# A change to a kernel

A Trainium2 kernel in raw Bass. Each change is traced through the code before it is run; then its result is given, and at the end why.

## The inputs

From the reference program:

~~~python
D_MODEL = 2048
BATCH = 1
SEQ = 256
DEPTH = 1
EPS = 1e-6
HEAD_DIM = 128
GLA_HEADS = 4
GLA_DK = 64
GLA_DV = 128
GLA_GATE_RANK = 16
GLA_TAU = 16.0
GLA_CHUNK = 64
DIL_HEADS = 12
DIL_PATTERNS = ((128, 1), (512, 4), (2048, 16))
ROPE_THETA = 500000.0
ROPE_DIM = HEAD_DIM // 4
MASK_VALUE = -1e30
PEER_HEADS = 8
PEER_NKEYS = 128
PEER_NEXPERTS = PEER_NKEYS * PEER_NKEYS
PEER_QDIM = 256
PEER_TOPK = 16
PEER_TOKEN_BLOCK = 128
GLA_QK_W = GLA_HEADS * GLA_DK
GLA_V_W = GLA_HEADS * GLA_DV
DIL_W = DIL_HEADS * HEAD_DIM
MIX_W = GLA_V_W + DIL_W
IN_SPLITS = (GLA_QK_W, GLA_QK_W, GLA_V_W, GLA_GATE_RANK, GLA_GATE_RANK, GLA_V_W, DIL_W, DIL_W, DIL_W)
IN_W = sum(IN_SPLITS)
MEM_LEN = 256
MIX_W_2 = D_MODEL
LRU_W = MIX_W_2 // 4
LRU_BLOCKS = 4
LRU_CONV = 4
LRU_C = 8.0
ML_W = 3 * MIX_W_2 // 8
ML_HEADS = 4
ML_DH = ML_W // ML_HEADS
ML_QKV_BLOCK = 4
ML_CONV = 4
ML_CHUNK = 128
MO_W = MIX_W_2 - LRU_W - ML_W
MO_HEADS = 6
MO_DH = MO_W // MO_HEADS
MOBA_BLOCK = 256
XA_DH = 128
def setup_inputs(seed=0):
    out = dict(first_inputs(seed))
    for name, value in second_inputs(seed + 1).items():
        if name != "x":
            out[name + "_2"] = value
    return out
def setup_inputs(seed=0):
    import zlib
    import numpy as np
    out = dict(_drawn_inputs(seed))
    spreads = {}
    factors = {'gla_bias_f': 2.737,
     'gla_out_g': 3.418,
     'q_norm_g': 5.546,
     'k_norm_g': 5.154,
     'mix_norm_g_2': 2.759,
     'lru_conv_b_2': 2.798,
     'lru_ba_2': 23.104,
     'lru_bx_2': 8.0,
     'ml_conv_b_2': 5.744,
     'ml_bi_2': 64.0,
     'ml_norm_g_2': 8.0,
     'xa_norm_g_2': 8.0,
     'mem_norm_g_2': 8.0,
     'final_norm_g_2': 7.48}
    for name, (base, spread) in spreads.items():
        noise = np.random.default_rng([zlib.crc32(name.encode()), seed]).standard_normal(out[name].shape)
        drawn = base * np.exp(spread * noise) if base else spread * noise
        out[name] = jnp.asarray(drawn.astype(out[name].dtype))
    for name, factor in factors.items():
        out[name] = (out[name] * factor).astype(out[name].dtype)
    return out
~~~

## The kernel

This version passes the check below. Parts that the changes do not touch are left out, as marked.

~~~python
import math
from contextlib import ExitStack
import numpy as np
import concourse.bass as bass
from concourse import mybir
F32 = mybir.dt.float32
F32R = mybir.dt.float32r
U32 = mybir.dt.uint32
I32 = mybir.dt.int32
ALU = mybir.AluOpType
ACT = mybir.ActivationFunctionType
AX = mybir.AxisListType
P = 128
D = 2048
T = 256
NT = T // P
KC = D // P
EPS = 1e-6
LN_EPS = 1e-5
NEG = -1e30
GLA_H, GLA_DK, GLA_DV, GLA_RANK, GLA_CHUNK, GLA_TAU = 4, 64, 128, 16, 64, 16.0
DIL_H, HD = 12, 128
# ... lines 23 to 25 left out
PEER_H, PEER_K, PEER_TOP = 8, 128, 16
LRU_W, ML_W, MO_W = 512, 768, 768
ML_H, ML_DH, ML_C = 4, 192, P
MLC = ML_W // ML_C
MO_H, XA_H = 6, 4
# ... lines 31 to 65 left out
    return np.ascontiguousarray(b.reshape(MO_H, NT, P, T).transpose(2, 0, 1, 3), dtype=np.float32).reshape(P, -1)
def pack(parts):
    at, n = {}, 0
    for name, a in parts.items():
        at[name] = (n, a.shape[1])
        n += a.shape[1]
    return np.ascontiguousarray(np.concatenate(list(parts.values()), axis=1)), at
# ... lines 73 to 77 left out
GATE_M = 72
# ... lines 79 to 83 left out
    def take(self, *dims, parts=P):
        n = int(np.prod(dims))
        for i, ap in enumerate(self.aps):
            if self.used[i] + n <= ap.shape[1]:
                at = self.used[i]
                self.used[i] += n
                return shaped(ap[0:parts, at:at + n], *dims)
        raise ValueError(f"no room for {dims}")
class Chain:
    def __init__(self, eng, sem, count=0):
        self.eng, self.sem, self.count = eng, sem, count
    def __call__(self, ins):
        self.count += 1
        ins.then_inc(self.sem, 1)
        self.eng.wait_ge(self.sem, self.count)
class Program:
    def __init__(self, nc, ctx, ins, out, where):
        self.nc, self.ctx, self.ins, self.out, self.where = nc, ctx, ins, out, where
        self.chunks = self.used = self.groups = 0
# ... lines 103 to 118 left out
        self.sums = self.sb("sums", NT * 4 + 2)
        self.work = self.sb("work", 6144)
        self.work_r = self.rounded("work_r", 6144)
        self.banks = [ctx.enter_context(nc.psum_tensor(f"bank{i}", [P, 512], F32)) for i in range(8)]
        self.x3 = shaped(self.x[:, :], NT, D)
        self.act3 = shaped(self.act_t[:, :], KC, T)
        self.mix3 = shaped(self.mix_t[:, :], KC, T)
        self.slots = shaped(self.ring[:, :], NSLOT, SLOT)
# ... lines 127 to 138 left out
    def sb(self, name, n):
        return self.ctx.enter_context(self.nc.sbuf_tensor(name, [P, n], F32))
    def rounded(self, name, n):
        return self.nc.alloc_sbuf_tensor_at(name, [P, n], F32R, offset=self.nc.sbuf_base - 4 * n)
    def lasting_sem(self, name):
        return self.ctx.enter_context(self.nc.semaphore(name))
    def sem(self, name):
        self.stage_sems.append(self.nc.alloc_semaphore(name=name))
        return self.stage_sems[-1]
    def recycle(self):
        nums = sorted(s.num for s in self.stage_sems)
        starts = [n for n in nums if n - 1 not in nums]
        with self.nc.Block() as block:
            @block.gpsimd
            def _(pool):
# ... lines 154 to 162 left out
        at = NT * 4
        act.activation(self.sums[:, at:at + 1], self.c("ones")[:, 0:1], ACT.Sqrt)
    def load_exp(self, act):
        at = NT * 4 + 1
        act.activation(self.sums[:, at:at + 1], self.c("ones")[:, 0:1], ACT.Exp)
    def c(self, name, *dims):
        at, n = self.where[name]
        return shaped(self.const[:, at:at + n], *(dims or (n,)))
DEEP = 2
SLOTS = 16 // DEEP
PER_TICK = 4 // DEEP
AHEAD = 3
class Job:
    def __init__(self, w, kind, dest, act, m=P, keep=None, add=False, deep=None):
        self.w, self.kind, self.dest, self.act, self.m, self.add = w, kind, dest, act, m, add
        self.keep = keep or m
        self.blocks, _, _, self.cols = w.shape
        self.groups = self.cols // m if kind == "feat" else NT
        self.deep = deep or DEEP
        self.chunks = KC // self.deep
        self.add_waits = ()
        self.taken_beside = self.squared_beside = False
        self.scale = None
# ... lines 186 to 195 left out
        self.needs = []
class Stream:
    def __init__(self, k, order, banks=range(8), late_banks=None):
        self.k, self.chunks, self.taken, self.started = k, [], {}, 0
# ... lines 200 to 226 left out
    def at(self, job, b, s=0):
# ... lines 228 to 234 left out
        at = deep * (c.b * c.job.chunks + c.s if c.job.kind == "fold" else c.s)
# ... lines 236 to 238 left out
    def start(self, sp, count=SLOTS):
        for p in range(min(count, len(self.chunks))):
            self.load(sp, p)
# ... lines 242 to 255 left out
def project(k, stream, name, splits=(), upcoming=None, beside=None, junk=None):
    nc = k.nc
    beside = beside or Beside()
    chunks = stream.chunks
    act_high, act_low = k.sem(name + "_act_high"), k.sem(name + "_act_low")
    plain = lambda ap: ap.bitcast(F32)
    def high(c):
        return k.pieces_r[:, SLOTS + c.slot, 0:c.job.deep * c.job.cols]
    def low(c):
# ... lines 265 to 279 left out
    def take_out(eng, c):
        job = c.job
        for g, i in enumerate(c.banks):
# ... lines 283 to 286 left out
            else:
                src = k.banks[i][0:job.keep, 0:T] if job.kind == "feat" else k.banks[i][:, 0:job.cols]
                scale = 1.0 if job.scale is None else job.scale[:, g:g + 1]
# ... lines 290 to 295 left out
    def taken_at(p):
        last = p - AHEAD * PER_TICK + PER_TICK - 1
# ... lines 298 to 300 left out
    with nc.Block() as block:
        @block.sync
        def _(sp):
# ... lines 304 to 311 left out
        if beside.pool:
            @block.gpsimd
            def _(pool):
# ... lines 315 to 317 left out
        def _(act):
            at, rest = beside.runner(act, beside.scalar)
            for p in range(len(chunks) + AHEAD * PER_TICK):
# ... lines 321 to 330 left out
                if p < len(chunks):
                    c = chunks[p]
                    act.wait_ge(k.loaded[c.slot], 16 * (c.n // SLOTS + 1))
                    act.activation(high(c), raw(c), ACT.Copy).then_inc(k.weights_high, 1)
# ... lines 335 to 338 left out
        def _(dve):
            at, rest = beside.runner(dve, beside.vector)
            for p in range(len(chunks) + AHEAD * PER_TICK):
# ... lines 342 to 349 left out
                if p < len(chunks):
                    c = chunks[p]
                    dve.wait_ge(k.weights_high, c.n + 1)
                    dve.tensor_tensor(low(c), raw(c), plain(high(c)), ALU.subtract).then_inc(k.weights_low, 1)
# ... lines 354 to 357 left out
        def _(pe):
# ... lines 359 to 388 left out
class MixNorm:
    def __init__(self, k):
        col = lambda i: k.sums[:, i:i + 1]
        self.sum0, self.mean0, self.sd0, self.rstd0, self.half_a, self.half_b, self.sum1, self.mean1 = (col(i) for i in range(8))
        self.sd1, self.rstd1 = self.half_a, self.half_b
        self.diag = [k.h[:, 12800 + t * P:12800 + (t + 1) * P] for t in range(NT)]
        self.hi, self.lo = shaped(k.act_r[:, :], KC, T), shaped(k.mix_r[:, :], KC, T)
# ... lines 396 to 404 stand in the diff
        return act.activation(self.hi[:, kc, t * P:(t + 1) * P], self.turned_at(kc), ACT.Copy, scale=self.gain[:, kc:kc + 1])
    def take_low(self, dve, t, kc):
        at = slice(t * P, (t + 1) * P)
# ... lines 408 to 456 stand in the diff
        self.h3 = shaped(h[:, 0:NT * H_W], NT, H_W)
        self.gd_t = h[0:32, NT * H_W:NT * H_W + T]
        area = Area(h[:, NT * H_W + T:])
        self.gains = area.take(2, HD)
        self.qk_ss, self.qk_sd, self.qk_rs = (area.take(QK_BLOCKS, QK_HEADS) for _ in range(3))
# ... lines 462 to 464 left out
        self.ms1, self.sd1, self.rstd1 = (area.take(NT) for _ in range(3))
        area = Area(x[:, :])
# ... lines 467 to 470 left out
        area = Area(w[:, :])
# ... lines 472 to 475 left out
        self.turned = shaped(w[:, 0:2048], 2 * DIL_G, T)
# ... lines 477 to 480 left out
        area = Area(w[:, 5120:5632])
# ... lines 482 to 488 left out
def norm1_beside(k, mem, beside, stream, name="norm1"):
    B, gain, ins = k.banks, k.c("norm1_g"), k.ins
    x_hi, x_lo = shaped(k.mix_r[:, :], KC, T), shaped(k.act_r[:, :], KC, T)
    junk = shaped(k.h[:, 0:NT * D], NT, 4, 512)
    ident_in, const_in, x_turned, x_high, x_low, squared_act, squared_dve, own, meaned, rooted, inverted = (
        k.sem(f"{name}_{n}") for n in ("ident_in", "const_in", "x_turned", "x_high", "x_low", "squared_act", "squared_dve",
                                       "own", "meaned", "rooted", "inverted"))
    x_in = [k.sem(f"{name}_x_in{b}") for b in range(4)]
# ... lines 497 to 501 left out
    def load(sp):
        yield -AHEAD
        sp.dma_start(k.const[:, 0:FIRST_CONSTS], ins["consts"][:, 0:FIRST_CONSTS]).then_inc(ident_in, 16)
        for b in range(4):
            if b == 2:
                yield TICKS[b]
            sp.dma_start(k.x3[:, :, cols(b)], x_rows[:, :, cols(b)]).then_inc(x_in[b], 16)
# ... lines 509 to 566 left out
        stream.chunks[n].needs = [(x_low, KC // 2 * (n + 1))]
    return const_in
def gla_beside(k, mem, beside, const_in, gates_in, qk_in, v_in, r_in, name="gla"):
    ins, B = k.ins, dict(zip(range(4, 8), k.banks[4:8]))
# ... lines 571 to 574 left out
    S = lambda n: k.sem(f"{name}_{n}")
    arrived, cleared, summed = S("arrived"), S("cleared"), S("summed")
    logits, sized, exped, logged = (S(n) for n in ("logits", "sized", "exped", "logged"))
    la_ready, sums, tails, tails_out, exp_done, dec_done, q_done, k_done, ke_done = (S(n) for n in (
        "la_ready", "sums", "tails", "tails_out", "exp_done", "dec_done", "q_done", "k_done", "ke_done"))
    q_turned, q_out, k_turned, k_out, scores, kept, incs, states, o_done, o_sq, o_ms, o_sd, y_done, silu_done, y_turned, y_high, y_low = (
        S(n) for n in ("q_turned", "q_out", "k_turned", "k_out", "scores", "kept", "incs", "states", "o_done",
                       "o_sq", "o_ms", "o_sd", "y_done", "silu_done", "y_turned", "y_high", "y_low"))
# ... lines 583 to 623 left out
        for bank, src, turned in ((4, q_in, q_turned), (6, k_in, k_turned)):
# ... lines 625 to 727 left out
        step = Chain(dve, S("dve_own"))
# ... lines 729 to 816 left out
DIL_G = 4
# ... lines 818 to 823 left out
    arrived, squared, meaned, rooted, rotated = (k.sem(f"{name}_{n}") for n in ("arrived", "squared", "meaned", "rooted", "rotated"))
    cos, sin = k.c("cos", NT, HALF), k.c("sin", NT, HALF)
    at = lambda n: (H_QD, H_KD)[n % 2] + n // 2 * 512
# ... lines 827 to 840 left out
        step = Chain(dve, k.sem(f"{name}_own"))
# ... lines 842 to 868 left out
def dilated_beside(k, mem, beside, rotated, v_in, gla_low, in_ended, name="dilated"):
    B = dict(zip(range(4, 8), k.banks[4:8]))
    h3, turned_t, s_sb, p_sb, pt_sb, top, den = mem.h3, mem.turned, mem.s_sb, mem.p_sb, mem.pt_sb, mem.top, mem.den
    logc = k.c("logc")
    S = lambda n: k.sem(f"{name}_{n}")
    qk_turned, qk_taken, scored, biased, topped, exped, inverted, divided, turned, taken, mixed, stored, high, low = (S(n) for n in (
        "qk_turned", "qk_taken", "scored", "biased", "topped", "exped", "inverted", "divided", "turned", "taken", "mixed",
        "stored", "high", "low"))
    flat = lambda ap: ap.rearrange("p a b -> p (a b)")
    at = lambda n: (H_QD, H_KD)[n % 2] + n // 2 * 512
    GROUPS = DIL_H // DIL_G
    LAST = DIL_H - DIL_G
# ... lines 881 to 989 left out
    def scalar_exp(act):
        for h, tick in enumerate(DIL_TICKS):
# ... lines 992 to 995 left out
            for t in range(NT):
                act.activation(p_sb[:, h % 2, t, :], s_sb[:, h % 2, t, :], ACT.Exp, bias=top[:, h, t:t + 1],
                               accum_out=den[:, 0, h, t:t + 1]).then_inc(exped, 1)
# ... lines 999 to 1009 left out
def norm2_beside(k, mem, beside, stream, out1, rstd, name="norm2"):
    B, gain = k.banks, k.c("norm2_g")
    turned, taken_act, taken_dve, own, meaned, rooted, inverted = (k.sem(f"{name}_{n}") for n in (
        "turned", "taken_act", "taken_dve", "own", "meaned", "rooted", "inverted"))
    first, end = stream.at(out1, 2), len(stream.chunks)
# ... lines 1015 to 1053 left out
def first_block(k, from_act, residual, rstd):
    ins = k.ins
    mem = FirstMemory(k)
    gates = Job(ins["w_in_gates"], "feat", lambda b, g: mem.gd_t, from_act, m=GATE_M, keep=32, deep=KC // 2)
# ... lines 1058 to 1061 left out
        at = slice(n * s, n * s + n)
        return (mem.gla_hi[:, at, :], mem.gla_lo[:, at, :]) if at.start < GLA_H else (mem.out_hi(at), mem.out_lo(at))
    gla.scale = dil.scale = mem.rstd1
    out1 = Job(ins["w_out"], "tok", residual, mixed, add=True)
    order = [c for job in (gates, gla, dil) for c in job.in_order()] + out1.in_pairs()
    stream = Stream(k, order, banks=range(4), late_banks={(id(out1), 2): (4, 5), (id(out1), 3): (6, 7)})
# ... lines 1068 to 1071 left out
    last = stream.chunks[stream.at(dil, dil.blocks - 1, dil.chunks - 1)]
    low, stored = dilated_beside(k, mem, beside, rotated, [stream.out(dil, 3 * g + 2) for g in range(DIL_H // DIL_G)], gla_low,
                         (k.group_done, last.before + NT))
    x_back = k.sem("x_back")
    query_in = [k.sem(f"query_in{i}") for i in range(3)]
    keys_in, gain_in = k.sem("keys_in"), k.sem("gain_in")
    def load(sp):
# ... lines 1079 to 1081 left out
        sp.dma_start(k.x3, ins["x"].rearrange("(t p) d -> p t d", p=P)).then_inc(x_back, 16)
# ... lines 1083 to 1086 left out
        sp.dma_start(shaped(k.h[:, 8192:10240], 2 * PEER_H, PEER_K), ins["sub_keys"]).then_inc(keys_in, 16)
# ... lines 1088 to 1093 left out
        stream.chunks[stream.at(out1, 0, s)].needs = [need]
# ... lines 1095 to 1106 left out
def query_piece(k, room, kc):
    half = KC // 2
    if room < 2:
        at = k.h[:, room * 4096 + kc // half * 2048:room * 4096 + kc // half * 2048 + 2048]
    else:
        at = k.h[:, 10240:12288] if kc >= half else k.mem_kv[:, :]
    return shaped(at, half, 2 * PEER_K)
def load_query(sp, k, head, loaded):
    w = k.ins["w_query"][head] if head < PEER_H else k.ins["xa_wkv"][head - PEER_H]
    room, _ = query_room(head)
    half = KC // 2
    for kc in (0, half):
        sp.dma_start(query_piece(k, room, kc), w[:, kc:kc + half, :]).then_inc(loaded[room], 16)
def peer(k, query_in, keys_in, gain_in, rstd, norm, upcoming, name="peer"):
    nc, ins, B = k.nc, k.ins, k.banks
    UNITS, K, DEPTH = NT * PEER_H, PEER_TOP, 4
# ... lines 1123 to 1132 left out
    slots = shaped(k.ring[:, :], DEPTH, 2, D)
    mem = shaped(k.h[:, 8192:12288], NT, D)
    act_rows = shaped(k.act_t[:, :], NT, D)
    area = Area(k.work[:, :])
    staged = area.take(2, 2, PEER_K)
    later = area.take(PEER_H, 2 * PEER_K)
    rest = area.take(2, PEER_K)
    cand = area.take(2, K, K)
    hot = area.take(2, K, K)
    diag = area.take(2, P)
# ... lines 1143 to 1148 stand in the diff
    top_i = area.take(2, K).bitcast(U32)
    top_f = area.take(2, K)
    best = area.take(2, K)
    best_i = area.take(K).bitcast(U32)
    part_i = area.take(2, K).bitcast(U32)
    part_f = area.take(2, K)
    e_best = area.take(2, K)
    low, total, inv = area.take(2, 1), area.take(2, 1), area.take(2, 1)
    dots = area.take(2, K)
    gelu = area.take(2, K)
    S = lambda n: k.sem(f"{name}_{n}")
    query_done, query_out, scored, stored, staged_done = S("query_done"), S("query_out"), S("scored"), S("stored"), S("staged")
    first_query, first_out, first_scored, first_staged = (S(n) for n in ("first_query", "first_out", "first_scored", "first_staged"))
    selected, gated, gates_ready, own, act_own = (S(n) for n in ("selected", "gated", "gates_ready", "own", "act_own"))
    dotted, added, diag_ready, acc_out, gained = (S(n) for n in ("dotted", "added", "diag_ready", "acc_out", "gained"))
    mem_in, mem_squared, mem_meaned, mem_rooted, mem_own, mem_scaled, mem_turned, mem_out = (S(n) for n in (
        "mem_in", "mem_squared", "mem_meaned", "mem_rooted", "mem_own", "mem_scaled", "mem_turned", "mem_out"))
# ... lines 1166 to 1172 stand in the diff
            sp.wait_ge(gained, NT)
            load_query(sp, k, 2, query_in)
            for head in range(3, PEER_H):
                sp.wait_ge(query_done, query_before(head) + 1)
                load_query(sp, k, head, query_in)
            sp.wait_ge(scored, PEER_H)
            sp.dma_start(mem, ins["mem"].rearrange("(t p) d -> p t d", p=P)).then_inc(mem_in, 16)
            for head in range(KV0, KV1):
                sp.wait_ge(query_done, query_before(head) + 1)
# ... lines 1182 to 1189 stand in the diff
                bank = B[4 + p]
                if parts[0] == 0:
                    pe.wait_ge(*query_there(head))
# ... lines 1193 to 1214 left out
            def first_tokens(f, t, bank, part=range(KC)):
                for kc in part:
                    m = pe.matmul(bank, wq(0, kc)[:, f * PEER_K:(f + 1) * PEER_K], k.act3[:, kc, t * P:(t + 1) * P],
                                  start=kc == 0, stop=kc == KC - 1)
                return m
            def first_score(c):
                pe.wait_ge(first_out, c + 1)
# ... lines 1222 to 1234 stand in the diff
                    pe.wait_ge(stored, PEER_H)
                if g >= 4:
                    pe.wait_ge(mem_out, g - 3)
# ... lines 1238 to 1247 left out
            first_tokens(1, 0, B[5][:, 0:P], range(6, KC)).then_inc(first_query, 1)
# ... lines 1249 to 1259 left out
            for n in range(UNITS):
                for j in range(K):
                    if n < PEER_H - 2:
                        query(n + 2, n % 2, [j])
                    if n == PEER_H + 1 and j % 2 == 0:
# ... lines 1265 to 1274 stand in the diff
        def _(act):
            flat = lambda a: a.rearrange("p a b -> p (a b)")
            step = Chain(act, act_own)
            def take_query(head, p):
                act.wait_ge(query_done, head + 1)
                act.activation(flat(q_t[:, p, :, :]), B[4 + p][:, :], ACT.Copy).then_inc(query_out, 1)
            def stage(n, p):
                if n >= 2:
                    act.wait_ge(selected, n - 1)
                if n < PEER_H:
                    act.wait_ge(scored, n + 1)
                    act.activation(flat(staged[:, p, :, :]), B[6 + p][:, 0:256], ACT.Copy, scale=rstd[:, 0:1]).then_inc(staged_done, 1)
                    act.activation(later[:, n, :], B[6 + p][:, 256:512], ACT.Copy, scale=rstd[:, 1:2]).then_inc(stored, 1)
                    return
                if n == PEER_H:
                    act.wait_ge(stored, PEER_H)
                act.activation(flat(staged[:, p, :, :]), later[:, n - PEER_H, :], ACT.Copy).then_inc(staged_done, 1)
            def gate(n, p):
                act.wait_ge(selected, n + 1)
                act.activation(e_best[:, p, :], best[:, p, :], ACT.Exp, bias=low[:, p, :], accum_out=total[:, p, :]).then_inc(gated, 1)
            def weigh(n, j):
                d, p = n * K + j, n % 2
                if j == 0:
# ... lines 1298 to 1304 stand in the diff
            def take_memory(piece):
                head = KV0 + piece
# ... lines 1307 to 1311 left out
                act.activation(dst, src, ACT.Copy).then_inc(query_out, 1)
            for f in range(2):
                act.wait_ge(first_query, f + 1)
                act.activation(q_t[:, 0, f, 0:P], B[4 + f][:, 0:P], ACT.Copy).then_inc(first_out, 1)
            for c in range(2):
                act.wait_ge(first_scored, c + 1)
                act.activation(staged[:, 0, c, :], B[6 + c][:, 0:PEER_K], ACT.Copy, scale=rstd[:, 0:1]).then_inc(staged_done if c else first_staged, 1)
            act.wait_ge(query_done, 1)
            act.activation(q_t[:, 0, :, P:2 * P], shaped(B[0][:, 0:2 * P], 2, P), ACT.Copy).then_inc(query_out, 1)
            act.wait_ge(scored, 1)
            act.activation(later[:, 0, :], B[1][:, 0:2 * PEER_K], ACT.Copy, scale=rstd[:, 1:2]).then_inc(stored, 1)
            take_query(1, 1)
            gate(0, 0)
            for n in range(UNITS):
# ... lines 1326 to 1328 left out
                for j in range(K):
                    weigh(n, j)
                    if n == PEER_H - 1 and j == 4:
                        act.wait_ge(mem_in, 16)
                        for t in range(NT):
                            act.activation(act_rows[:, t, :], mem[:, t, :], ACT.Square, accum_out=mem_ms[:, t:t + 1]).then_inc(mem_squared, 1)
                    if n == PEER_H and j == 4:
                        act.wait_ge(mem_meaned, 1)
# ... lines 1337 to 1355 stand in the diff
                        act.wait_ge(mem_turned, g + 1)
                        for e in range(2):
                            kc = 2 * g + e
                            m = act.activation(k.act3[:, kc, :], B[4 + g % 4][:, e * T:(e + 1) * T], ACT.Copy,
                                               scale=k.c("mem_g")[:, kc:kc + 1])
                        m.then_inc(mem_out, 1)
                if n + 2 < PEER_H:
                    take_query(n + 2, p)
# ... lines 1364 to 1369 stand in the diff
                pool.wait_ge(selected, n + 1)
                for j in range(K):
                    d = n * K + j
# ... lines 1373 to 1381 stand in the diff
            flat = lambda a: a.rearrange("p a b -> p (a b)")
            dve.wait_ge(gain_in, 16)
            for t in range(NT):
                dve.scalar_tensor_tensor(xn[:, t, :], k.x3[:, t, :], rstd[:, t:t + 1], gain, ALU.mult, ALU.mult).then_inc(gained, 1)
            dve.wait_ge(gained, NT)
            def top16(src, values, index, rest_):
                dve.nop(nofuse=True)
                step(dve.max(values[:, 0:8], src))
                dve.nop(nofuse=True)
                dve.max_index(index[:, 0:8], values[:, 0:8], src)
                step(dve.match_replace(rest_, values[:, 0:8], src, -3.0e38))
                dve.nop(nofuse=True)
# ... lines 1394 to 1399 stand in the diff
                        dve.wait_ge(first_staged, 1)
                    else:
# ... lines 1402 to 1414 left out
                for c in range(2):
                    m = dve.tensor_tensor(hot[:, c, :, :], part_f[:, c, :].unsqueeze(2).to_broadcast([P, K, K]),
                                          k.c("iota").unsqueeze(1).to_broadcast([P, K, K]), ALU.is_equal)
                step(m)
                yield
                for c in range(2):
                    m = dve.tensor_tensor(hot[:, c, :, :], hot[:, c, :, :], top_f[:, c, :].unsqueeze(1).to_broadcast([P, K, K]),
# ... lines 1422 to 1427 stand in the diff
                dve.wait_ge(gated, n + 1)
                step(dve.reciprocal(inv[:, p, :], total[:, p, :]))
                dve.tensor_scalar(gates[:, p, :], e_best[:, p, :], inv[:, p, :], None, ALU.mult).then_inc(gates_ready, 1)
            def take_sums(t):
                dve.wait_ge(added, (t + 1) * PEER_H * K)
                for c in range(4):
                    dst = k.x3[:, t, c * 512:(c + 1) * 512]
                    dve.tensor_tensor(dst, B[c][:, :], dst, ALU.add).then_inc(acc_out, 1)
# ... lines 1436 to 1438 left out
            for n in range(UNITS):
                p, t = n % 2, n // PEER_H
                pieces = select(n + 1, 1 - p) if n + 1 < UNITS else iter(())
                for j in range(K):
# ... lines 1443 to 1448 left out
                    if n == PEER_H - 1 and j == 12:
                        dve.wait_ge(mem_squared, NT)
                        dve.tensor_scalar(mem_rstd, mem_ms, 1.0 / D, EPS, ALU.mult, ALU.add).then_inc(mem_meaned, 1)
                    if n == PEER_H and j == 12:
                        dve.wait_ge(mem_rooted, 1)
                        dve.reciprocal(mem_ms, mem_sd).then_inc(mem_own, 1)
# ... lines 1455 to 1480 stand in the diff
    for c in chunks:
        m = dve.tensor_scalar(out[:, c, :], x[:, c, :], w[:, c, TAPS - 1:TAPS], b[:, c:c + 1], ALU.mult, ALU.add)
# ... lines 1483 to 1497 left out
        area = Area(x[:, :])
        self.xc, self.gate_i, self.a, self.th = (area.take(CH, T) for _ in range(4))
        area = Area(w[:, :])
# ... lines 1501 to 1532 left out
        area = Area(w[:, 3072:])
        self.mo_s, self.mo_p, self.mo_pt = (area.take(2, NT, T) for _ in range(3))
        area = Area(h[:, S_SPARE:S_ML_U])
# ... lines 1536 to 1540 left out
def lru_beside(k, mem, beside, x_in, z_in, spilled, sums_out, name="lru"):
    ins, B = k.ins, k.banks[4:8]
# ... lines 1543 to 1550 left out
    S = lambda n: k.sem(f"{name}_{n}")
    arrived, own, e_asked, e_done, conv_done, gates_in, gates_out, dec_done, exps, uu, rooted, silued, done = (S(n) for n in (
# ... lines 1553 to 1560 left out
        step = Chain(dve, own)
# ... lines 1562 to 1636 left out
    at = hh * ML_DH
# ... lines 1638 to 1641 left out
def mlstm_beside(k, mem, beside, gates_in, u_in, oz_in, lru_gates_out, a_done, name="ml"):
    ins, B = k.ins, dict(zip(range(4, 8), k.banks[4:8]))
# ... lines 1644 to 1653 left out
    gates = shaped(B[7][:, 0:16], NT, 8)
    S = lambda n: k.sem(f"{name}_{n}")
    arrived, norm_in, own, turned_gates, sized, logged, lf_done, sums, diag_c, a_turned, diag_done, m_spread = (S(n) for n in (
# ... lines 1657 to 1660 left out
    kt_in, kt_out, scored, weighted, turned, taken, state_in, state_out, summed, num_out, n_done, ones_set = (S(n) for n in (
# ... lines 1662 to 1664 left out
    oz_done, meaned, squared, rooted, y_done, y_turned, y_high, y_low = (S(n) for n in (
# ... lines 1666 to 1686 left out
        step = Chain(dve, own)
# ... lines 1688 to 1713 left out
            dve.tensor_tensor(s_sb[:, t, :, :], k.c("ident").unsqueeze(1).to_broadcast([P, ML_H, P]),
                              c_row[:, t, :].unsqueeze(2).to_broadcast([P, ML_H, P]), ALU.mult).then_inc(diag_c, 1)
# ... lines 1716 to 1718 left out
        dve.tensor_scalar(diag4, k.c("ident")[0:4, 0:4], top4, None, ALU.mult).then_inc(diag_done, 1)
# ... lines 1720 to 1798 left out
        def take_sums(t):
            for b in range(2):
                dve.wait_ge(summed, 2 * t + b + 1)
                src = shaped(B[4 + b][:, 0:2 * VW], 2, VW)
                i = 4 * t + 2 * b
                dve.tensor_copy(num[:, i:i + 2, :], src[:, :, 0:ML_DH])
                m = dve.tensor_copy(den[:, t, 2 * b:2 * b + 2].unsqueeze(2), src[:, :, ML_DH:VW])
                m.then_inc(num_out, 1)
# ... lines 1807 to 1979 left out
        act.activation(size, size, ACT.Exp, scale=-1.0).then_inc(logged, 1)
# ... lines 1981 to 2033 left out
    high, low = k.sem(f"{name}_high"), k.sem(f"{name}_low")
# ... lines 2035 to 2049 left out
    ins, B = k.ins, dict(zip(range(4, 8), k.banks[4:8]))
    q, kk, zz, v, alibi = mem.mo_q, mem.mo_k, mem.mo_z, mem.mo_v, mem.alibi
    s_sb, p_sb, pt_sb, top, den = mem.mo_s, mem.mo_p, mem.mo_pt, mem.mo_top, mem.mo_den
    S = lambda n: k.sem(f"{name}_{n}")
    arrived, scored, biased, topped, exped, inverted, divided, turned, taken, mixed, silued, stored, high, low = (S(n) for n in (
        "arrived", "scored", "biased", "topped", "exped", "inverted", "divided", "turned", "taken", "mixed", "silued",
        "stored", "high", "low"))
# ... lines 2057 to 2172 left out
    area = Area(k.work[:, :])
    ms, sd, inv = area.take(NT), area.take(NT), area.take(NT)
    meaned, rooted, own, done, stored = (k.sem(f"{name}_{n}") for n in ("meaned", "rooted", "own", "done", "stored"))
# ... lines 2176 to 2208 left out
        norm = MixNorm(k)
        jobs, stream = second_stream(k, norm, from_act, residual)
# ... lines 2211 to 2216 left out
        area = Area(k.h[:, S_SPARE + 64:S_ML_U])
        self.ms, self.sd, self.scale = (area.take(NT) for _ in range(3))
# ... lines 2219 to 2221 left out
        self.junk = shaped(k.h[:, S_MO_Q + MO_H * T:S_MO_Q + MO_H * T + NT * D], NT, 4, 512)
# ... lines 2223 to 2225 left out
def memory_beside(k, room, beside, stream, out2, mem_q, mem_out, name="xa"):
    B = k.banks
    first = stream.at(mem_q, 0)
    at = lambda n: (first + n) / PER_TICK
# ... lines 2230 to 2321 left out
        def take(h):
            act.wait_ge(turned, h + 1)
            if h >= 2:
                act.wait_ge(mixed, h - 1)
            act.activation(flat(pt_sb[:, h % 2, :, :]), B[6][:, :], ACT.Copy).then_inc(taken, 1)
# ... lines 2327 to 2548 left out
def kernel(**inputs):
# ... lines 2550 to 2553 left out
    ins = {name: nc.dram_tensor(f"in_{name}_dram", a.shape, mybir.dt.from_np(a.dtype), kind="ExternalInput").ap()
# ... lines 2555 to 2559 left out
~~~

## The check

Each version is built for the chip and then run in the instruction-level simulator with its race detector on. The run must end, and the outputs must be finite and agree with the reference within bounds. A version can fail by a data race, a semaphore race, a deadlock, NaN or inf, wrong values, a read of memory that it has not written, or a refusal by the build. The simulator fills memory that was never written with NaN and refuses most reads of bytes that still belong to an earlier tile. The race detector takes semaphore waits and drains, with what follows from them, as order. Queue order serves between TensorE's matmuls and transposes, except in the row-tile case below; on another engine it does not order a compute instruction's write after an earlier compute instruction's read, whatever the distance. It also counts as data races, when nothing orders them, two engines on one PSUM bank and 32-partition quadrant, reads included; two matmuls from different row tiles of one tiling mode into one bank and quadrant; and two Pool instructions in which different Q7 cores both read or both write the same 16 partitions, the cores being counted from each operand's start partition. A wait on an engine's compute instruction covers its earlier compute instructions. Most reads of SBUF or PSUM bytes last written under another tensor's name are refused, padding included.

## Change 1, to the kernel above

~~~diff
--- before.py
+++ after.py
@@ -396,9 +396,12 @@
         self.junk = shaped(k.h[:, S_ML_OZ:S_ML_OZ + 2048], 2, 1024)
         self.gain, self.banks = k.c("mix_g"), k.banks[4:8]
     def turned_at(self, kc):
-        return self.banks[kc // 4][:, kc % 4 * P:(kc % 4 + 1) * P]
+        at = kc // 8 * 2 + kc % 2
+        return self.banks[kc % 8 // 2][:, at * P:(at + 1) * P]
+    def group(self, g):
+        return (2 * g, 2 * g + 1, 2 * g + 8, 2 * g + 9)
     def turn(self, k, pe, t, g):
-        for kc in range(4 * g, 4 * g + 4):
+        for kc in self.group(g):
             m = pe.matmul(self.turned_at(kc), k.x3[:, t, kc * P:(kc + 1) * P], self.diag[t], start=True, stop=True)
         return m
     def take_high(self, act, t, kc):
@@ -408,49 +411,37 @@
         return dve.scalar_tensor_tensor(self.lo[:, kc, at], self.turned_at(kc), self.gain[:, kc:kc + 1],
                                         self.hi[:, kc, at].bitcast(F32), ALU.mult, ALU.subtract)
 def mix_norm_beside(k, norm, beside, stream, away, spilled, name="norm_mix"):
-    half_squared, meaned, rooted, inverted, diag_ready, turned, high, low, own = (k.sem(f"{name}_{n}") for n in (
-        "half_squared", "meaned", "rooted", "inverted", "diag_ready", "turned", "high", "low", "own"))
-    half = lambda e: k.x3[:, 1, e * 1024:(e + 1) * 1024]
+    turned, high, low = (k.sem(f"{name}_{n}") for n in ("turned", "high", "low"))
     def load(sp):
         yield 0
         sp.wait_ge(turned, 4)
         sp.dma_start(away, k.x[:, :]).then_inc(spilled, 16)
     def scalar(act):
-        yield -AHEAD
-        act.activation(norm.junk[:, 0, :], half(0), ACT.Square, accum_out=norm.half_a).then_inc(half_squared, 1)
-        act.wait_ge(meaned, 1)
-        act.activation(norm.sd1, norm.mean1, ACT.Sqrt).then_inc(rooted, 1)
         yield -AHEAD + 1
         for kc in range(KC):
-            act.wait_ge(turned, kc // 4 + 1)
+            act.wait_ge(turned, kc % 8 // 2 + 1)
+            if kc >= 8:
+                act.wait_ge(low, kc // 2 * 2 - 6 + 4)
             norm.take_high(act, 1, kc).then_inc(high, 1)
     def vector(dve):
         yield -AHEAD
-        dve.tensor_tensor_reduce(norm.junk[:, 1, :], half(1), half(1), 1.0, 0.0, ALU.mult, ALU.add, norm.half_b).then_inc(own, 1)
-        dve.wait_ge(own, 1)
-        dve.wait_ge(half_squared, 1)
-        dve.tensor_tensor(norm.sum1, norm.half_a, norm.half_b, ALU.add).then_inc(own, 1)
-        dve.wait_ge(own, 2)
-        dve.tensor_scalar(norm.mean1, norm.sum1, 1.0 / D, EPS, ALU.mult, ALU.add).then_inc(meaned, 1)
-        dve.wait_ge(rooted, 1)
-        dve.reciprocal(norm.rstd1, norm.sd1).then_inc(inverted, 1)
-        dve.wait_ge(inverted, 1)
-        dve.tensor_scalar(norm.diag[1], k.c("ident"), norm.rstd1, None, ALU.mult).then_inc(diag_ready, 1)
+        for kc in range(KC - 4, KC):
+            norm.take_low(dve, 0, kc).then_inc(low, 1)
         yield -AHEAD + 1
         for kc in range(KC):
-            dve.wait_ge(high, kc // 4 * 4 + 4)
+            dve.wait_ge(high, kc // 2 * 2 + 2)
             norm.take_low(dve, 1, kc).then_inc(low, 1)
     def tensor(pe):
         yield 0
-        pe.wait_ge(diag_ready, 1)
-        for g in range(4):
+        pe.wait_ge(low, 4)
+        for g in (0, 1, 2, 3):
             norm.turn(k, pe, 1, g).then_inc(turned, 1)
     beside.load.append(load)
     beside.tensor.append(tensor)
     beside.scalar.append(scalar)
     beside.vector.append(vector)
     for n in range(2):
-        stream.chunks[n].needs = [(low, KC // 2 * (n + 1))]
+        stream.chunks[n].needs = [(low, KC // 2 * (n + 1) + 4)]
 class FirstMemory:
     def __init__(self, k):
         h, x, w = k.h, k.x, k.work
@@ -1143,6 +1134,8 @@
     coef = area.take(2, K)
     gates = area.take(2, K)
     rows = area.take(2, K).bitcast(U32)
+    ends = area.take(2, 3).bitcast(U32)
+    end_row = area.take(2)
     pair = area.take(2, K)
     mem_ms, mem_sd, mem_rstd = area.take(NT), area.take(NT), area.take(NT)
     top = area.take(2, 2, K)
@@ -1166,7 +1159,15 @@
     row_in = [S(f"row_in{i}") for i in range(DEPTH)]
     norm_squared, norm_meaned, norm_rooted, norm_inverted, norm_diag, norm_turned, norm_high, norm_low = (S(n) for n in (
         "norm_squared", "norm_meaned", "norm_rooted", "norm_inverted", "norm_diag", "norm_turned", "norm_high", "norm_low"))
-    LAST, NORM_AT = UNITS - 1, (8, 10, 12, 14)
+    up_in = [S(f"up_in{i}") for i in range(4)]
+    ended, last_coef, tail_squared, tail_meaned, tail_rooted, tail_own = (S(n) for n in (
+        "ended", "last_coef", "tail_squared", "tail_meaned", "tail_rooted", "tail_own"))
+    LAST, NORM_AT, RESIDUAL_AT = UNITS - 1, (8, 10, 12, 14), 8
+    END = UNITS * K - 2
+    halves = ins["peer_rows"].rearrange("e (a d) -> (e a) d", a=2)
+    quarters = ins["peer_rows"].rearrange("e (a d) -> (e a) d", a=4)
+    tail_sum, tail_mean, tail_sd, tail_rstd = norm.sum0, norm.mean0, norm.sd0, norm.rstd0
+    tail_parts = k.sums[:, 4:8]
     with nc.Block() as block:
         @block.sync
         def _(sp):
@@ -1182,8 +1183,10 @@
                 load_query(sp, k, head, query_in)
             for i in range(DEPTH):
                 sp.wait_ge(row_in[i], 16 * (UNITS * K // DEPTH))
-            sp.wait_ge(added, UNITS * K - 2)
-            upcoming.start(sp, SLOTS // 2)
+            for i in range(4):
+                sp.wait_ge(up_in[i], 16)
+            sp.wait_ge(added, END)
+            upcoming.start(sp)
         @block.tensor
         def _(pe):
             def query(head, p, parts, of_memory=False):
@@ -1222,13 +1225,22 @@
                 pe.matmul(B[6 + c][:, 0:PEER_K], q_t[:, 0, c, 0:P], keys[:, c, :], start=True, stop=True).then_inc(first_scored, 1)
             def add_row(n, j):
                 d = n * K + j
-                first, last = n % PEER_H == 0 and j == 0, n % PEER_H == PEER_H - 1 and j == K - 1
+                first, last = n % PEER_H == 0 and j == 0, n == PEER_H - 1 and j == K - 1
                 if first and n:
                     pe.wait_ge(acc_out, 4)
                 pe.wait_ge(diag_ready, d + 1)
                 for c in range(4):
                     m = pe.matmul(B[c][:, :], diag[:, d % 2, :], slots[:, d % DEPTH, 1, c * 512:(c + 1) * 512], start=first, stop=last)
                 m.then_inc(added, 1)
+            def add_residual(c):
+                pe.matmul(B[c][:, :], k.c("ident"), k.x3[:, 1, c * 512:(c + 1) * 512], start=False, stop=False)
+            def add_end():
+                pe.wait_ge(diag_ready, END + 1)
+                for c in range(4):
+                    if c % 2 == 0:
+                        pe.wait_ge(up_in[c // 2], 16)
+                    pe.matmul(B[c][:, :], diag[:, END % 2, :], slots[:, END % DEPTH, 1, c * 512:(c + 1) * 512],
+                              start=False, stop=True).then_inc(ended, 1)
             def turn_memory(g):
                 if g == 0:
                     pe.wait_ge(mem_scaled, NT)
@@ -1265,10 +1277,15 @@
                         turn_memory(j // 2)
                     if 0 <= n - PEER_H - 2 < KV1 - KV0:
                         query(n - 2, n % 2, [j], of_memory=True)
-                    if n == LAST and j in NORM_AT:
+                    if n == LAST - 1 and j in NORM_AT:
                         pe.wait_ge(norm_diag, 1)
                         norm.turn(k, pe, 0, NORM_AT.index(j)).then_inc(norm_turned, 1)
-                    add_row(n, j)
+                    if n * K + j < END:
+                        add_row(n, j)
+                    if n == PEER_H and RESIDUAL_AT <= j < RESIDUAL_AT + 4:
+                        add_residual(j - RESIDUAL_AT)
+                if n == LAST:
+                    add_end()
                 if n < PEER_H - 2:
                     score(n + 2, n % 2)
         @block.scalar
@@ -1298,7 +1315,11 @@
                     act.wait_ge(gates_ready, n + 1)
                 act.wait_ge(dotted, d + 1)
                 step(act.activation(gelu[:, p, j:j + 1], dots[:, p, j:j + 1], ACT.Gelu_apprx_tanh))
-                step(act.activation(coef[:, p, j:j + 1], gelu[:, p, j:j + 1], ACT.Copy, scale=gates[:, p, j:j + 1]))
+                weighed = act.activation(coef[:, p, j:j + 1], gelu[:, p, j:j + 1], ACT.Copy, scale=gates[:, p, j:j + 1])
+                if d > END:
+                    weighed.then_inc(last_coef, 1)
+                    return
+                step(weighed)
                 if d >= 2:
                     act.wait_ge(added, d - 1)
                 act.activation(diag[:, d % 2, :], k.c("ident"), ACT.Copy, scale=coef[:, p, j:j + 1]).then_inc(diag_ready, 1)
@@ -1337,19 +1358,19 @@
                         act.activation(mem_sd, mem_rstd, ACT.Sqrt).then_inc(mem_rooted, 1)
                     if j == GATE_AT and n + 1 < UNITS:
                         gate(n + 1, 1 - p)
-                    if n == LAST and j == 1:
+                    if n == LAST - 1 and j == 1:
                         act.wait_ge(acc_out, 4)
                         act.activation(act_rows[:, 0, :], k.x3[:, 0, :], ACT.Square, accum_out=norm.sum0).then_inc(norm_squared, 1)
-                    if n == LAST and j == 3:
+                    if n == LAST - 1 and j == 3:
                         act.wait_ge(norm_meaned, 1)
                         act.activation(norm.sd0, norm.mean0, ACT.Sqrt).then_inc(norm_rooted, 1)
-                    if n == LAST and j == 6:
+                    if n == LAST - 1 and j == 6:
                         act.wait_ge(norm_inverted, 1)
                         act.activation(norm.diag[0], k.c("ident"), ACT.Copy, scale=norm.rstd0).then_inc(norm_diag, 1)
-                    if n == LAST and j - 1 in NORM_AT:
+                    if n == LAST - 1 and j - 1 in NORM_AT:
                         g = NORM_AT.index(j - 1)
                         act.wait_ge(norm_turned, g + 1)
-                        for kc in range(4 * g, 4 * g + 4):
+                        for kc in norm.group(g):
                             norm.take_high(act, 0, kc).then_inc(norm_high, 1)
                     if n == PEER_H + 1 and j % 2 == 1:
                         g = j // 2
@@ -1364,6 +1385,12 @@
                 if 0 <= n - PEER_H - 2 < KV1 - KV0:
                     take_memory(n - PEER_H - 2)
             k.load_sqrt(act)
+            for c in range(4):
+                act.wait_ge(acc_out, 5 + c)
+                act.activation(norm.junk[:, c // 2, c % 2 * 512:c % 2 * 512 + 512], k.x3[:, 1, c * 512:(c + 1) * 512], ACT.Square,
+                               accum_out=tail_parts[:, c:c + 1]).then_inc(tail_squared, 1)
+            act.wait_ge(tail_meaned, 1)
+            act.activation(tail_sd, tail_mean, ACT.Sqrt).then_inc(tail_rooted, 1)
         @block.gpsimd
         def _(pool):
             for n in range(UNITS):
@@ -1373,9 +1400,20 @@
                     if d >= DEPTH:
                         pool.wait_ge(added, d - DEPTH + 1)
                     pool.nop(nofuse=True)
+                    if d >= END:
+                        pool.indirect_dma_start(slots[:, d % DEPTH, 0, :], None, halves,
+                                                bass.IndirectOffsetOnAxis(ap=ends[:, d - END, 0:1], axis=0)) \
+                            .then_inc(row_in[d % DEPTH], 16)
+                        continue
                     pool.indirect_dma_start(slots[:, d % DEPTH, :, :].rearrange("p a b -> p (a b)"), None, ins["peer_rows"],
                                             bass.IndirectOffsetOnAxis(ap=rows[:, n % 2, j:j + 1], axis=0)) \
                         .then_inc(row_in[d % DEPTH], 16)
+            for e in range(2):
+                for half in range(2):
+                    pool.nop(nofuse=True)
+                    pool.indirect_dma_start(slots[:, (END + e) % DEPTH, 1, half * 1024:(half + 1) * 1024], None, quarters,
+                                            bass.IndirectOffsetOnAxis(ap=ends[:, e, 1 + half:2 + half], axis=0)) \
+                        .then_inc(up_in[2 * e + half], 16)
         @block.vector
         def _(dve):
             step = Chain(dve, own)
@@ -1394,6 +1432,11 @@
                 step(dve.max(values[:, 8:16], rest_))
                 dve.nop(nofuse=True)
                 step(dve.max_index(index[:, 8:16], values[:, 8:16], rest_))
+            def end_rows():
+                step(dve.scalar_tensor_tensor(end_row, pair[:, 0, K - 2:K], float(PEER_K), pair[:, 1, K - 2:K], ALU.mult, ALU.add))
+                dve.tensor_scalar(ends[:, :, 0], end_row, 2.0, None, ALU.mult)
+                dve.tensor_scalar(ends[:, :, 1], end_row, 4.0, 2.0, ALU.mult, ALU.add)
+                step(dve.tensor_scalar(ends[:, :, 2], end_row, 4.0, 3.0, ALU.mult, ALU.add))
             def select(n, p):
                 for c in range(2):
                     if n == 0 and c == 0:
@@ -1422,6 +1465,8 @@
                                           ALU.mult)
                 step(m)
                 step(dve.tensor_reduce(pair[:, :, :], hot[:, :, :, :], AX.X, ALU.add))
+                if n == LAST:
+                    end_rows()
                 dve.scalar_tensor_tensor(rows[:, p, :], pair[:, 0, :], float(PEER_K), pair[:, 1, :], ALU.mult, ALU.add) \
                    .then_inc(selected, 1)
             def weigh(n, p):
@@ -1455,26 +1500,39 @@
                         dve.wait_ge(mem_own, 1)
                         for m in range(NT):
                             dve.tensor_scalar(mem[:, m, :], mem[:, m, :], mem_ms[:, m:m + 1], None, ALU.mult).then_inc(mem_scaled, 1)
-                    if n == LAST and j == 3:
+                    if n == LAST - 1 and j == 3:
                         dve.wait_ge(norm_squared, 1)
                         dve.tensor_scalar(norm.mean0, norm.sum0, 1.0 / D, EPS, ALU.mult, ALU.add).then_inc(norm_meaned, 1)
-                    if n == LAST and j == 6:
+                    if n == LAST - 1 and j == 6:
                         dve.wait_ge(norm_rooted, 1)
                         dve.reciprocal(norm.rstd0, norm.sd0).then_inc(norm_inverted, 1)
-                    if n == LAST and j in (12, 14):
-                        for kc in range(2 * j - 24, 2 * j - 20):
-                            dve.wait_ge(norm_high, kc // 4 * 4 + 4)
-                            norm.take_low(dve, 0, kc).then_inc(norm_low, 1)
+                    if n == LAST and j in (8, 10):
+                        dve.wait_ge(norm_high, KC)
+                        for kc in range(2 * j - 16, 2 * j - 12):
+                            norm.take_low(dve, 0, kc)
                     d = n * K + j
                     row = slots[:, d % DEPTH, 0, :]
                     dve.wait_ge(row_in[d % DEPTH], 16 * (d // DEPTH + 1))
                     dve.tensor_tensor_reduce(row, row, xn[:, t, :], 1.0, 0.0, ALU.mult, ALU.add, dots[:, p, j:j + 1]) \
                        .then_inc(dotted, 1)
             dve.wait_ge(dotted, UNITS * K)
-            for kc in range(KC // 2, KC):
-                dve.wait_ge(norm_high, kc // 4 * 4 + 4)
-                norm.take_low(dve, 0, kc).then_inc(norm_low, 1)
-            take_sums(1)
+            for kc in range(KC // 2, KC - 4):
+                norm.take_low(dve, 0, kc)
+            dve.wait_ge(last_coef, 1)
+            for c in range(4):
+                if c % 2 == 0:
+                    dve.wait_ge(up_in[2 + c // 2], 16)
+                dve.wait_ge(ended, c + 1)
+                at = slice(c * 512, (c + 1) * 512)
+                dve.scalar_tensor_tensor(k.x3[:, 1, at], slots[:, (END + 1) % DEPTH, 1, at], coef[:, LAST % 2, K - 1:K], B[c][:, :],
+                                         ALU.mult, ALU.add).then_inc(acc_out, 1)
+            dve.wait_ge(tail_squared, 4)
+            tail = Chain(dve, tail_own)
+            tail(dve.tensor_reduce(tail_sum, tail_parts, AX.X, ALU.add))
+            dve.tensor_scalar(tail_mean, tail_sum, 1.0 / D, EPS, ALU.mult, ALU.add).then_inc(tail_meaned, 1)
+            dve.wait_ge(tail_rooted, 1)
+            tail(dve.reciprocal(tail_rstd, tail_sd))
+            tail(dve.tensor_scalar(norm.diag[1], k.c("ident"), tail_rstd, None, ALU.mult))
 S_LRU_Z, S_LRU_X, S_SPARE, S_ML_U, S_MO_Q, S_MO_K, S_MO_Z, S_ML_OZ, S_MO_V = 0, 1024, 2048, 2560, 4096, 5632, 7168, 8704, 11776
 LOG1P_TERMS = 8
 def conv(dve, step, out, x, w, b, chunks, done):
~~~

### Trace

1. Hunks in order.
   - `turned_at`/`group`: kc now maps to `self.banks[kc % 8 // 2]` (physical banks 4 to 7), four 128-column slots per bank.
   - `mix_norm_beside`: the token-tile-1 statistics leave; four `take_low` calls for tile 0 enter; waits on `turned`, `high`, `low` change; `needs` grows by 4.
   - `peer` areas: `ends` (6 words, U32) and `end_row` (2 words) in `k.work`.
   - `peer` semaphores: `up_in[0..3]`, `ended`, `last_coef`, four `tail_*`; `END` = 254; views `halves`, `quarters`; `tail_parts` = sums columns 4 to 7.
   - sync: waits on `up_in` and `added` 254, then `upcoming.start(sp)` with 8 pieces.
   - tensor: `add_row` only below 254, `add_residual`, `add_end`; tile-0 norm moves to n = 14.
   - scalar: last `coef` without a diag; norm at n = 14; four tail squares and a Sqrt.
   - gpsimd: rows 254 and 255 fetched as one half and two quarters.
   - vector: `end_rows`, norm at n = 14, `take_low` split, fused last row, tail statistics.

2. Mapping. kc = 0, 1, 8, 9 give bank index 0 and slots 0, 1, 2, 3; kc = 6, 7, 14, 15 give index 3. `group(3)` = (6, 7, 14, 15). Each group fills exactly one bank, 4*128 = 512 fp32. The printed loops over a group's kc (`turn`, the scalar loop at n = 14) go through `group`.

3. Does the n = 14 norm deadlock? Scalar at (14,1) has passed `weigh`, which needs `dotted` 226; vector issued that before its wait on `norm_squared` at j = 3. Scalar at j = 3 waits `norm_meaned`, issued by vector before its own j = 3 dot. Vector at j = 6 waits `norm_rooted` from scalar j = 3. PE at (14,8) waits `norm_diag` from scalar j = 6. Scalar at j = 9 waits `norm_turned` 1, issued before `add_row(14,8)`. The chain always points to earlier work, so no cycle.

4. Are banks 4 to 7 and `act_t` free at n = 14? Memory queries run while `n - PEER_H - 2 < KV1 - KV0`. KV0 and KV1 are left out; `xa_wkv` with four heads suggests four pieces, n = 10 to 13. `take_memory` closes each n on scalar, before the n = 14 square into `act_rows[:, 0, :]` and before `norm_diag`. PE's wait on `norm_diag` therefore covers scalar's earlier bank reads. The wait of `take_memory` itself stands in left-out lines.

5. `take_low` for tile 0: vector at (15,8) waits `norm_high` 16, all issued by scalar in n = 14, so no scalar read shares those banks. It writes kc 0 to 3, then 4 to 7 at j = 10; kc 8 to 11 come after `dve.wait_ge(dotted, UNITS * K)`; kc 12 to 15 in the next stage. Could these writes hit live `xn`? The placement of `xn` is left out; if it is in the mix tensor, kc 0 to 7 cover only tile 0's rows (dead since n = 7, with waits since) and kc 8 on cover tile 1's, released by the `dotted` wait. That closes either way.

6. Next-stage counts. Tile 0 gives `low` = 4; tile 1 gives 5 to 20. PE waits `low` 4 before overwriting banks 4 to 7, so the vector reads of kc 12 to 15 are finished. Scalar kc = 8 waits `kc // 2 * 2 - 6 + 4` = 6, meaning tile 1's kc 0 and 1 have left bank index 0. kc = 10 waits 8; kc = 14 waits 12, meaning kc 6 and 7 have left index 3. Vector kc = 0 waits `high` 2, kc = 8 waits 10, kc = 14 waits 16. While vector reads kc 6 (index 3), scalar can be at 8 (index 0) up to 13 (index 2), and waiting for 12 keeps it from 14. No bank is shared. PE's groups each write a bank once before `turned` releases it. `needs` are 12 and 20; the total is 20.

7. Could the new scalar wait on vector deadlock through `weights_high`? Both generators yield `-AHEAD + 1`. The old code at `-AHEAD` had scalar wait `meaned` from vector and vector wait `half_squared` from scalar in one tick, so the two runners already supported mutual waits. The runner placement lines are left out.

8. Rows 254 and 255. `end_rows` chains `end_row`, writes `2e`, `4e+2`, `4e+3`. The largest value is 4*16383+3 = 65535, exact in fp32 as the Trainium skill states exactness below 2^24. `halves` row 2e is the first 2048 values of expert e; `quarters` rows 4e+2 and 4e+3 are the second 2048. The last `step`, and `selected` 16 behind it, order the writes before Pool's reads. `quarters` has 65536 rows; how the builder encodes that count is not printed.

9. Slot reuse. d = 254 goes to slot 2 after `added` 251 (row 250 finished); d = 255 to slot 3 after `added` 252 (row 251 finished). The quarter fetches follow both waits on Pool. `row_in[2]` and `row_in[3]` still total 64 transfers, 1024. Each `up_in` gets one transfer, so 16 is the full count, which the skill's DMA page requires.

10. PE counts. `added` ends at 254. Scalar at d = 254 waits `added` 253; `diag_ready` reaches 255 = END + 1. At d = 255 it returns after `last_coef`, leaving no wait for 256; sync waits 254. `add_end` takes c = 0, 1 after `up_in[0]` and c = 2, 3 after `up_in[1]`, matching 1024-column quarters.

11. PSUM flags. For n = 8, j = 0 sets `start` on banks 0 to 3; the residual at j = 8 to 11 accumulates on them; `add_end` stops. Residual is `ident` times `x3[:, 1]` in fp32, added once, and the final instruction no longer reads `x3`. The sum is B + coef*up, the same value.

12. Final vector instruction: SBUF slot 3, pointer `coef`, one PSUM tensor input, which the skill's PSUM page permits. It waits `last_coef`, `up_in[2]`/`up_in[3]` and `ended` c+1. `ended` also covers PE's earlier read of `x3[:, 1]`. `acc_out` moves 5 to 8, and scalar waits 5 + c.

13. Does `upcoming.start(sp)` overwrite rows 254 and 255? Slots 2 and 3 are ring columns 8192 to 16383. `high` uses `pieces_r[:, SLOTS + c.slot]`. The slot view takes the ring as 4*2*2048 = 16384 columns; the piece width is left out. With 2*512 = 1024 per piece, raw pieces 0 to 7 end at 8191, inside slots 0 and 1. Those are released by `added` 254 (rows 252, 253). A width of 2048 would put 16 pieces at 32768 columns, twice the ring. The suspicion closes on that arithmetic, not on a printed definition. Continuation in `project` is left out; `started` exists in `Stream`.

14. Tail. `tail_parts` columns are written by four Squares, then `tail_squared` 4. Junk h 8704 to 10751 held keys, memory and query pieces, whose reads scalar has waited past through `scored`, `mem_turned` and the query copies. `sum0`, `mean0`, `rstd0` are overwritten after vector waited `norm_high` 16, which follows scalar's diag read; `sd0` after scalar waited `norm_inverted`. The `Chain` closes `reciprocal` before `diag[1]`. PE reads `diag[1]` after `low` 4, a later vector instruction.

15. Weighing. No printed line gives a fault. The riskiest access is the eight-piece ring load beside slots 2 and 3, closed by `sp.wait_ge(added, END)` with 1024-column pieces. Residual doubt: the piece width, `quarters`' 65536 rows and left-out runner lines. The forecast is a pass.

Verdict before the run: it passes the check (chance of passing: 82 in 100).

### Result

The version passed the check.

## Why change 1 passed

A near version failed with a data race:

~~~text
PsumBankConflict: PSUM bank conflict (core 0): DVE READ(bank4) and the earlier Activation READ(bank4) both use PSUM bank 4, partitions 0-31, and nothing orders them: the earlier instruction is Activation instruction #1199 and engine DVE is only synchronized with Activation instructions through #1196.
Prior Instruction I-11031 : ACT Activation wait:S[norm_mix_turned]>=1 out=[dt.float32r@act_r_50_set+896:[[4096, 128], [1, 128]]] in=[dt.float32@bank4_set+384:[[512, 128], [1, 128]], 0, dt.float32@const_set+163:[[3010, 128], [1, 1]], 0] func=ActivationFunctionType.Copy  update:S[norm_mix_high]++1
[cut]
~~~

From that version to this one (the hunks that bear on the fault; 6 others are left out):

~~~diff
--- before.py
+++ after.py
@@ -397,7 +397,10 @@
         self.gain, self.banks = k.c("mix_g"), k.banks[4:8]
     def turned_at(self, kc):
-        return self.banks[kc // 4][:, kc % 4 * P:(kc % 4 + 1) * P]
+        at = kc // 8 * 2 + kc % 2
+        return self.banks[kc % 8 // 2][:, at * P:(at + 1) * P]
+    def group(self, g):
+        return (2 * g, 2 * g + 1, 2 * g + 8, 2 * g + 9)
     def turn(self, k, pe, t, g):
-        for kc in range(4 * g, 4 * g + 4):
+        for kc in self.group(g):
             m = pe.matmul(self.turned_at(kc), k.x3[:, t, kc * P:(kc + 1) * P], self.diag[t], start=True, stop=True)
         return m
@@ -417,16 +420,20 @@
         yield -AHEAD + 1
         for kc in range(KC):
-            act.wait_ge(turned, kc // 4 + 1)
+            act.wait_ge(turned, kc % 8 // 2 + 1)
+            if kc >= 8:
+                act.wait_ge(low, kc // 2 * 2 - 6 + 4)
             norm.take_high(act, 1, kc).then_inc(high, 1)
     def vector(dve):
+        yield -AHEAD
+        for kc in range(KC - 4, KC):
+            norm.take_low(dve, 0, kc).then_inc(low, 1)
         yield -AHEAD + 1
         for kc in range(KC):
-            dve.wait_ge(high, kc + 1)
-            if kc >= KC - 4:
-                norm.take_low(dve, 0, kc)
+            dve.wait_ge(high, kc // 2 * 2 + 2)
             norm.take_low(dve, 1, kc).then_inc(low, 1)
     def tensor(pe):
         yield 0
-        for g in range(4):
+        pe.wait_ge(low, 4)
+        for g in (0, 1, 2, 3):
             norm.turn(k, pe, 1, g).then_inc(turned, 1)
     beside.load.append(load)
~~~

The riskiest place is the next stage, where scalar (`take_high`) and vector (`take_low`) read the same PSUM banks 4 to 7. The rule comes from the check and the PSUM skill page: two engines on one bank and quadrant conflict, reads included.

In the near version vector did `dve.wait_ge(high, kc + 1)`. After kc = 0 it read bank 4 while scalar, still inside the four kc of that bank, was not held. The message shows this: a DVE read of bank4 against an Activation read at `bank4_set+384`, the slot of kc = 3, with DVE synchronized only through #1196 while the read is #1199, three instructions later. The DVE instruction is likely `take_low` of kc = 0.

The passing version gives each bank the kc pairs 2g, 2g+1 and 2g+8, 2g+9. `dve.wait_ge(high, kc // 2 * 2 + 2)` holds vector until scalar has finished the pair. `act.wait_ge(low, kc // 2 * 2 - 6 + 4)` keeps scalar from returning to a bank until vector has finished its first pair. Tile 0's last four reads now come first, and `pe.wait_ge(low, 4)` holds PE until they finish.

On a chip. No chip run of this version is shown, and a pass in the simulator leaves that open.

The trace in hindsight. The forecast was right. Step 6 decided it: pair waits and the return wait on `low` keep scalar and vector in different banks; its values 6, 8, 12 and 2, 10, 16 recount correctly.
Step 13 holds in "Those are released by `added` 254 (rows 252, 253)": `added` 254 means rows 0 to 253 are finished by PE, and the last users of slots 0 and 1 are 252 and 253. Its 1024 piece width is assumed, not printed, as the step itself says. The pass settles that load for the checker, and likewise the 65536-row `quarters` view.
Steps 4, 5, 7 and 13 rested on left-out lines: KV bounds, `xn`, runner and piece width. Step 14's junk lifetime also did.

To carry over. When two engines both read PSUM results in a pipeline, check that each wait covers the other engine's whole stay in the bank, and that a later return to that bank waits for the other reader to leave.
